# A change to a kernel

A Trainium2 kernel in raw Bass for eight cores. Each change is traced through the code before it is run; then its result is given, and at the end why.

## The inputs

From the reference program:

~~~python
D_MODEL = 1024
BATCH = 1
SEQ = 1024
DEPTH = 1
DN_HEADS = 8
DN_HEAD_DIM = 128
DN_WIDTH = DN_HEADS * DN_HEAD_DIM
DN_CONV = 4
DN_CHUNK = 64
SB_HEADS = 8
SB_HEAD_DIM = 128
SB_WIDTH = SB_HEADS * SB_HEAD_DIM
SB_BLOCK = 128
D_FF = 2816
FFN_CONV = 3
EPS = 1e-6
DN_QKV_END = 3 * DN_WIDTH
DN_A_END = DN_QKV_END + DN_HEADS
DN_B_END = DN_A_END + DN_HEADS
DN_G_END = DN_B_END + DN_WIDTH
SB_QKV_END = DN_G_END + 3 * SB_WIDTH
IN_WIDTH = SB_QKV_END + 2 * D_MODEL
SPLIT_IDX = (DN_QKV_END, DN_A_END, DN_B_END, DN_G_END, SB_QKV_END)
kernel_name = 'hybrid_gdn_stickbreak_convffn'
_drawn_inputs = setup_inputs
def setup_inputs(seed: int = 0) -> dict:
    key = jax.random.key(seed)
    ks = jax.random.split(key, 20)
    L = DEPTH
    nrm = lambda k, shape, fan_in: jax.random.normal(k, shape, jnp.float32) * (fan_in ** -0.5)
    gain = lambda k, shape: 1.0 + 0.02 * jax.random.normal(k, shape, jnp.float32)
    x = jax.random.normal(ks[0], (BATCH, SEQ, D_MODEL), jnp.float32)
    norm1_w = gain(ks[1], (L, D_MODEL))
    w_in = nrm(ks[2], (L, D_MODEL, IN_WIDTH), D_MODEL)
    dn_conv_w = nrm(ks[3], (L, DN_CONV, 3 * DN_WIDTH), DN_CONV)
    dn_A_log = jnp.log(jax.random.uniform(ks[4], (L, DN_HEADS), jnp.float32, 1.0, 16.0))
    dt = jnp.exp(jax.random.uniform(ks[5], (L, DN_HEADS), jnp.float32, np.log(1e-3), np.log(1e-1)))
    dn_dt_bias = dt + jnp.log(-jnp.expm1(-dt))
    dn_norm_w = gain(ks[6], (L, DN_HEAD_DIM))
    w_proj_dn = nrm(ks[7], (L, DN_WIDTH, D_MODEL), DN_WIDTH)
    w_proj_sb = nrm(ks[8], (L, SB_WIDTH, D_MODEL), SB_WIDTH)
    w_out = nrm(ks[9], (L, D_MODEL, D_MODEL), D_MODEL)
    norm2_w = gain(ks[10], (L, D_MODEL))
    ffn_w_up = nrm(ks[11], (L, D_MODEL, 2 * D_FF), D_MODEL)
    ffn_conv_w = nrm(ks[12], (L, FFN_CONV, 2 * D_FF), FFN_CONV)
    ffn_w_down = nrm(ks[13], (L, D_FF, D_MODEL), D_FF)
    norm_f_w = gain(ks[14], (D_MODEL,))
    return {'x': x, 'norm1_w': norm1_w, 'w_in': w_in, 'dn_conv_w': dn_conv_w,
            'dn_A_log': dn_A_log, 'dn_dt_bias': dn_dt_bias, 'dn_norm_w': dn_norm_w,
            'w_proj_dn': w_proj_dn, 'w_proj_sb': w_proj_sb, 'w_out': w_out,
            'norm2_w': norm2_w, 'ffn_w_up': ffn_w_up, 'ffn_conv_w': ffn_conv_w,
            'ffn_w_down': ffn_w_down, 'norm_f_w': norm_f_w}
def setup_inputs(seed=0):
    import zlib
    import numpy as np
    out = dict(_drawn_inputs(seed))
    spreads = {}
    factors = {'norm1_w': 3.724, 'dn_norm_w': 8.0, 'norm2_w': 12.62, 'norm_f_w': 8.264}
    for name, (base, spread) in spreads.items():
        noise = np.random.default_rng([zlib.crc32(name.encode()), seed]).standard_normal(out[name].shape)
        drawn = base * np.exp(spread * noise) if base else spread * noise
        out[name] = __import__('jax').numpy.asarray(drawn.astype(out[name].dtype))
    for name, factor in factors.items():
        out[name] = (out[name] * factor).astype(out[name].dtype)
    return out
~~~

## The kernel

This version passes the check below. Parts that the changes do not touch are left out, as marked.

~~~python
from contextlib import ExitStack
import numpy as np
import concourse.bass as bass
from concourse import mybir
P = 128
CORES = 8
F32 = mybir.dt.float32
F32R = mybir.dt.float32r
BF16 = mybir.dt.bfloat16
ALU = mybir.AluOpType
ACT = mybir.ActivationFunctionType
EPS = 1e-6
BIG = 1e30
HEADS = 8
HALF = 512
LEVELS = 7
FFN_TAPS = 3
DN_TAPS = 4
HALO = FFN_TAPS - 1
OWN = P + HALO
QOWN = OWN + DN_TAPS - 1
O0 = P - HALO
def numbered(names):
    return {name: i + 1 for i, name in enumerate(names)}
# ... lines 25 to 29 left out
DN_V, DN_K, SB_V, SB_K = range(4)
DN_Q, DN_G, SB_Q = range(3)
# ... lines 32 to 38 left out
PARTS = projection_parts()
# ... lines 40 to 42 left out
PART_SLOT = [t for t, parts in enumerate(PARTS_IN_SLOT) for _ in range(parts)]
HALF_DONE = {(u, half): t for (u, half, k), t in zip(PARTS, PART_SLOT) if k == 7}
OWN_DONE = {u: t for (u, half, k), t in zip(PARTS, PART_SLOT) if half is None}
CONV_START = {(u, half): HALF_DONE[u, half] + 1 for u in (DN_V, DN_K) for half in (0, 1)}
Q_CONV = max(OWN_DONE[DN_Q] + 1, CONV_START[DN_K, 1] + DN_TAPS)
def delta_steps():
# ... lines 49 to 52 left out
    for level in range(1, LEVELS):
        pe += [f"P{level}", f"X{level}", f"Y{level}"]
        act += [f"P{level}", f"K{level}"]
        dve += [f"X{level}", f"Y{level}"]
# ... lines 57 to 62 left out
    dve += ["no", "fo"]
    return numbered(pe), numbered(act), numbered(dve), numbered(pool)
D_PE, D_ACT, D_DVE, D_POOL = delta_steps()
SCANS = 4
A_PE = numbered(["v0", "v1", "z", "hz", "t1", "t0", "ht", "o"])
# ... lines 68 to 75 stand in the diff
    return h * len(table) + table[name]
def build(nc, x_t, norm1, w_frame, w_own, w_ab, conv, a_log, dt_bias, dn_norm, w_tail, norm2,
          ffn_conv, norm_f, out):
    KB, T = x_t.shape[1], x_t.shape[2]
    D = KB * P
    TB = T // P
    FB = ffn_conv.shape[1] // 2
    SCALE = float(P) ** -0.5
    OWN_FIRST = T - OWN
    HKEYS = T - P
# ... lines 86 to 90 left out
    DOWN_RING = 3
    DOWN_LAG = 2
    whole = ExitStack()
    with whole:
        def sem(name):
            return whole.enter_context(nc.semaphore(name))
        def sb(name, shape, dt=F32, ctx=whole):
            return ctx.enter_context(nc.sbuf_tensor(name, shape, dt))
        identf, ones = sb("identf", [P, P]), sb("ones", [P, P])
        identb = sb("identb", [P, P], BF16)
        eps, eps_q = sb("eps", [P, 1]), sb("eps_q", [P, 1])
        n1_own = sb("n1_own", [P, KB, QOWN])
        x_own = sb("x_own", [P, KB, OWN])
        rstd_rows = sb("rstd_rows", [P, T])
        o_dn, o_sb = sb("o_dn", [P, HEADS, OWN]), sb("o_sb", [P, HEADS, OWN])
        w_raw = [sb(f"w_raw{i}", [P, KB, P]) for i in (0, 1)]
        w_hi = [sb(f"w_hi{i}", [P, KB, P], F32R) for i in (0, 1)]
        w_lo = [sb(f"w_lo{i}", [P, KB, P], F32R) for i in (0, 1)]
        wo = [sb(f"wo{i}", [P, KB, P]) for i in range(OWN_RING)]
        scratch = sb("scratch", [P, KB, T])
        xs = [scratch[:, i, :] for i in range(KB)]
        X, Y, Y2, C0, C1, dec, vb, kd = xs
        Cs, Ys = [C0, C1], [Y, Y2]
        R = sb("R", [P, T // 2])
        ck, nk, nv, sig = (sb(n, [P, T]) for n in ("ck", "nk", "nv", "sig"))
        pre = sb("pre", [P, DN_TAPS - 1 + T])
        nsk, nsv = sb("nsk", [P, T]), sb("nsv", [P, T])
        sv = sb("sv", [P, TB, P])
        keep, beta = C1, X
        aT = sb("aT", [P, TB, OWN])
        hkeep, hbeta = C0[0:HALO, 0:HKEYS], Y2[0:HALO, 0:HKEYS]
        nq, eg = sb("nq", [P, 2 * P]), sb("eg", [P, 2 * P])
# ... lines 123 to 129 left out
        sums, logs, rows = sb("sums", [P, 2, TB]), sb("logs", [P, 2, TB]), sb("rows", [P, 3, TB])
        inv = sb("inv", [P, TB])
        G, BETA, NBEG, EGL, EGLAST = range(5)
        tab = sb("tab", [P, HEADS, 5, TB])
        cwt = sb("cwt", [P, HEADS, 3, DN_TAPS])
# ... lines 135 to 137 left out
        level_mask = sb("level_mask", [P, LEVELS, P], BF16)
        psum = whole.enter_context(nc.psum_tensor("psum", [P, 8, HALF], F32))
        gemm_bank = [psum[:, 0, :], psum[:, 1, :]]
        z_bank = psum[:, 2:4, :].rearrange("p b n -> p (b n)")
        z_pair = [psum[:, 2, :], psum[:, 3, :]]
# ... lines 143 to 152 stand in the diff
        conv_taps, q_taps = sem("conv_taps"), sem("q_taps")
        sigmoids, silus = sem("sigmoids"), sem("silus")
        delta_products, delta_act = sem("delta_products"), sem("delta_act")
        delta_vec, delta_pool = sem("delta_vec"), sem("delta_pool")
        attn_products, attn_act = sem("attn_products"), sem("attn_act")
        attn_vec, attn_pool = sem("attn_vec"), sem("attn_pool")
        gates_done, x_rstd = sem("gates_done"), sem("x_rstd")
        def chunk(n):
            return slice(n * P, (n + 1) * P)
        def halves(i):
            return slice(i * HALF, (i + 1) * HALF)
        def unit(h, u):
            return BIG_UNITS * h + u
        def own_unit(h, u):
            return OWN_UNITS * h + u
        def head_of(h, u):
            head = h - 1 if u == SB_K else h
            return head if 0 <= head < HEADS else None
# ... lines 171 to 177 stand in the diff
                sp.wait_ge(own_done, O - OWN_RING + 1)
            sp.dma_start(wo[O % OWN_RING][:, :, :], w_own[O]).then_inc(own_landed[O % OWN_RING], 16)
# ... lines 180 to 193 stand in the diff
                if head_of(h, u) is None:
                    continue
                U = unit(head_of(h, u), u) + 2
                if t == HALF_DONE[u, 1] + 1 and U < BIG_UNITS * HEADS:
                    made.append(U)
            return made
# ... lines 200 to 206 stand in the diff
                               start=(k == 0), stop=(k == KB - 1))
            if ks[-1] == KB - 1:
                mm.then_inc(own_done, 1)
        def first_tap(v, y, products, w, width, taps):
            v.scalar_tensor_tensor(out=y, in0=products, scalar=w[:, DN_TAPS - 1:DN_TAPS], in1=width,
                                   op0=ALU.mult, op1=ALU.mult).then_inc(taps, 1)
        def conv_tap(v, y, x, w, j, taps, value):
# ... lines 214 to 220 stand in the diff
                if half is None:
                    if u == DN_Q and h:
                        pe.wait_ge(attn_act, step(h - 1, A_ACT, "hbeta"))
# ... lines 224 to 244 stand in the diff
                if u in CONVOLVED and t == done + 5:
                    y, name, _ = CONVOLVED[u]
                    act.wait_ge(conv_taps, step(h, CONVS, f"{name}{half}3"))
                    if h or u == DN_K or half:
                        act.wait_ge(silus, silus_before(h, name, half))
                    act.activation(sig[:, halves(half)], y[:, halves(half)], ACT.Sigmoid).then_inc(sigmoids, 1)
            for u, done in OWN_DONE.items():
                O = own_unit(h, u)
                if u == DN_Q and t == Q_CONV + 4:
# ... lines 254 to 257 left out
                if u == DN_G and t == G_SIG:
                    act.wait_ge(own_read, O + 1)
                    act.wait_ge(silus, step(h, SILUS, "q"))
                    act.activation(sig_o[:, :], ng[h % 2][:, :], ACT.Sigmoid).then_inc(sigmoids, 1)
        G_SIG = max(OWN_DONE[DN_G] + 2, Q_CONV + 5)
# ... lines 263 to 266 left out
        def normed(v, dst, products, width, signal):
            v.tensor_tensor(dst, products, rstd_rows[:, T - width:T], ALU.mult).then_inc(signal, 1)
        def vec_project(v, h, t):
            for (u, half), done in HALF_DONE.items():
                head = head_of(h, u)
# ... lines 272 to 286 stand in the diff
                    dst = pre[:, DN_TAPS - 1 + half * HALF:DN_TAPS - 1 + (half + 1) * HALF]
                else:
# ... lines 289 to 295 stand in the diff
                    continue
                v.wait_ge(own_done, O + 1)
                if u == DN_Q:
                    first_tap(v, nq[:, O0:2 * P], own_bank(O, QOWN)[:, DN_TAPS - 1:QOWN], cwt[:, h, 0, :],
                              rstd_rows[:, T - OWN:T], q_taps)
                    if h:
                        v.wait_ge(q_taps, DN_TAPS * h)
                    normed(v, pre_q[:, :], own_bank(O, QOWN), QOWN, own_read)
# ... lines 304 to 309 left out
            for (u, half), first in CONV_START.items():
                y, name, row = CONVOLVED[u]
# ... lines 312 to 314 left out
                if j == 1:
                    v.wait_ge(gemm_read, 2 * unit(h, u) + half + 1)
# ... lines 317 to 320 left out
            if 1 <= j < DN_TAPS and h < HEADS:
                if j == 1:
                    v.wait_ge(own_read, own_unit(h, DN_Q) + 1)
# ... lines 324 to 359 left out
        def pe_delta(pe, h, t):
            def turn(i, bank, src):
                for q in range(4):
                    tr = pe.transpose(bank[:, chunk(q)], src[:, chunk(4 * i + q)], identf[:, :])
                tr.then_inc(delta_products, 1)
            def as_rows(bank, table, chunks):
                for q, n in enumerate(chunks):
                    tr = pe.transpose(bank[:, chunk(q)], table[:, n:n + 1].to_broadcast([P, P]), identf[:, :])
# ... lines 368 to 375 left out
            if t == 1:
# ... lines 377 to 380 left out
                for q in (0, 1):
                    tr = pe.transpose(dbank[0][:, chunk(q)], nq[:, chunk(q)], identf[:, :])
# ... lines 383 to 395 left out
            if t == 7:
                for i in (0, 1):
                    pe.wait_ge(delta_vec, step(h, D_DVE, f"D{i}"))
                    for q in range(4):
                        mm = pe.matmul(z_pair[i][:, chunk(q)], ck[:, chunk(4 * i + q)], ck[:, chunk(4 * i + q)],
                                       start=True, stop=True)
                    mm.then_inc(delta_products, 1)
            if t == 8:
                for n, cols in OWN_COLS.items():
                    mm = pe.matmul(dbank[0][:, 2 * P + cols.start:2 * P + cols.stop], ck[:, chunk(n)], nq[:, cols],
# ... lines 406 to 414 left out
            if part == 0:
# ... lines 416 to 420 left out
                for n in range(TB):
                    rows_, q = placed(n)
                    mm = pe.matmul(dbank[0][rows_, first(q)], Cs[level % 2][:, first(n)], y[:, second(n)], start=True, stop=True)
                mm.then_inc(delta_products, 1)
                for q in range(TB // 2):
                    tr = pe.transpose(dbank[1][:, chunk(q)], y[:, chunk(q)], identf[:, :])
                tr.then_inc(delta_products, 1)
            if part == 1:
                pe.wait_ge(delta_act, step(h, D_ACT, f"P{level}"))
                pe.wait_ge(delta_vec, step(h, D_DVE, f"X{level}"))
                for q in range(TB // 2):
                    mm = pe.matmul(dbank[1][:, chunk(q)], X[:, chunk(q)], R[:, chunk(q)], start=True, stop=True)
# ... lines 433 to 629 left out
        def pe_attn(pe, h, t):
            if t == V_SLOT:
                pe.wait_ge(gemm_read, 2 * unit(h, SB_V) + 2)
                pe.wait_ge(delta_vec, step(h, D_DVE, "L1"))
                for i in (0, 1):
                    for q in range(4):
                        tr = pe.transpose(z_pair[i][:, chunk(q)], nsv[:, chunk(4 * i + q)], identf[:, :])
                    tr.then_inc(attn_products, 1)
            if t == Z_SLOT:
# ... lines 639 to 643 left out
                pe.matmul(z_bank[:, T - P:T], identb[:, :], z_mask[:, :], start=False, stop=True,
                          skip_group_check=True).then_inc(attn_products, 1)
            if t == Z_SLOT + 4:
# ... lines 647 to 650 left out
                pe.matmul(z_bank[0:HALO, HKEYS - P:HKEYS], identb[:, O0:P], z_mask[:, :], start=False, stop=True,
                          skip_group_check=True).then_inc(attn_products, 1)
            for r, slot in SHARES_TURN.items():
                if t == slot:
                    pe.wait_ge(attn_pool, step(h, A_POOL, f"a{r}"))
                    for j in range(4 * r, 4 * r + 4):
                        tr = pe.transpose(side_bank[r][:, chunk(j % 4)], beta[:, chunk(j)], identf[:, :])
                    tr.then_inc(attn_products, 1)
            if t == HALO_SLOT + 8:
                pe.wait_ge(attn_pool, step(h, A_POOL, "ha"))
                pe.wait_ge(attn_act, step(h, A_ACT, "t0"))
                for j in range(HB):
                    tr = pe.transpose(t_bank[:, HALO * j:HALO * (j + 1)], hbeta[:, chunk(j)], identf[0:HALO, 0:HALO])
                tr.then_inc(attn_products, 1)
            if t == HALO_SLOT + 10:
                pe.wait_ge(attn_vec, step(h, A_DVE, "ht"))
                for j in range(TB):
                    mm = pe.matmul(ao_bank[:, 0:OWN], sv[:, j, :], aT[:, j, :], start=(j == 0), stop=(j == TB - 1))
# ... lines 669 to 693 left out
        def vec_attn(v, h, t):
            def scan(k, i, names):
# ... lines 696 to 701 left out
                v.tensor_tensor_scan(piece, piece, piece, k[:, first + w:first + w + 1] if i else 1.0,
                                     ALU.mult, ALU.bypass).then_inc(attn_vec, 1)
# ... lines 704 to 713 left out
        def pool_attn(pool, h, t):
            def shares(k, b, first, last):
                pool.tensor_tensor(b[:, first:last], b[:, first:last], k[:, first + 1:last + 1], ALU.mult).then_inc(attn_pool, 1)
            for r, done in ((1, SCANS // 2), (0, SCANS)):
                if t == Z_SLOT + done + 1 - r:
                    pool.wait_ge(attn_act, step(h, A_ACT, f"beta{r}"))
                    pool.wait_ge(attn_vec, step(h, A_DVE, f"scan{done - 1}"))
                    shares(keep, beta, r * HALF, min((r + 1) * HALF, T - 1))
# ... lines 722 to 725 left out
        LAST_SLOTS = HALF_DONE[SB_K, 1] + 2
        def first_slots(h):
            return LAST_SLOTS if h == HEADS - 1 else SLOTS
        frame_ctx = ExitStack()
        with frame_ctx:
# ... lines 731 to 760 stand in the diff
                    load_unit(sp, 0)
                    sp.dma_start(n1w, norm1).then_inc(c_norm, 16)
# ... lines 763 to 769 stand in the diff
                    sp.dma_start(al_b, a_log[0:1, :].to_broadcast([P, HEADS])).then_inc(c_small, 16)
                    sp.dma_start(dnw[:, :], dn_norm).then_inc(c_small, 16)
                    sp.dma_start(cwt[:, :, :, :], conv).then_inc(c_small, 16)
                    for u in range(OWN_UNITS):
                        load_own(sp, own_unit(0, u))
                    sp.dma_start(x_own[:, :, :], x_t[:, :, OWN_FIRST:T]).then_inc(x_own_in, 16)
                    for h in range(HEADS):
                        if h:
                            load_unit(sp, unit(h, DN_V))
                            load_unit(sp, unit(h, DN_K))
                            for u in range(OWN_UNITS):
                                load_own(sp, own_unit(h, u))
                        load_unit(sp, unit(h, SB_V))
                        load_unit(sp, unit(h, SB_K))
                    for g in range(OWN_RING):
                        load_own(sp, FIRST_GATE + g)
                    sp.wait_ge(x_own_in, 16)
                @block.gpsimd
                def _(pool):
# ... lines 789 to 792 left out
                        pool.wait_ge(masks, count[0])
                    g = nc.gpsimd
                    done(g.memset(ones[:, :], 1.0))
                    done(g.memset(eps[:, :], EPS))
                    done(g.memset(eps_q[:, :], EPS * P))
# ... lines 798 to 812 stand in the diff
                    done(g.memset(pos_mask[:, :], 0.0))
                    done(g.affine_select(out=pos_mask[:, :], in_=pos_mask[:, :], compare_op=ALU.is_gt,
                                         fill=BIG, base=0, pattern=[[-1, P]], channel_multiplier=1))
                    done(g.memset(neg_mask[:, :], 0.0))
                    done(g.affine_select(out=neg_mask[:, :], in_=neg_mask[:, :], compare_op=ALU.is_ge,
                                         fill=-BIG, base=0, pattern=[[1, P]], channel_multiplier=-1))
                    done(g.tensor_copy(identb[:, :], identf[:, :]))
# ... lines 820 to 833 left out
                    for h in range(-1, HEADS):
                        for t in range(first_slots(h)):
# ... lines 836 to 838 left out
                            if h < HEADS - 1:
                                pool_project(pool, h + 1, t)
                            for U in splits_at(h + 1, t):
                                split_lo(pool, U)
# ... lines 843 to 907 stand in the diff
                        for t in range(first_slots(h)):
                            pe_attn(pe, h, t)
                            pe_delta(pe, h, t)
                            pe_project(pe, h + 1, t, n1_hi, n1_lo)
                @block.scalar
                def _(act):
                    act.wait_ge(masks, 3)
                    def high_part(half, k):
                        act.wait_ge(x_landed[KB * half + k], 16)
# ... lines 917 to 947 stand in the diff
                        act.wait_ge(tab_dve, TAB_DVE["negabs"])
                        act.activation(t2, t1, ACT.Exp).then_inc(tab_act, 1)
                        act.activation(ea, al_b, ACT.Exp).then_inc(tab_act, 1)
                        act.wait_ge(tab_act, TAB_ACT["exp"])
                        act.activation(t3, t2, ACT.Ln, bias=ones[:, 0:1]).then_inc(tab_act, 1)
                    def decays():
                        act.wait_ge(tab_dve, TAB_DVE["left"])
                        act.activation(t2, tab[:, :, G, :], ACT.Exp).then_inc(tab_act, 1)
                        act.activation(tab[:, :, EGL, :], t1, ACT.Exp).then_inc(tab_act, 1)
                        act.activation(tab[:, :, EGLAST, :],
                                       sum_bank[:, 64:128].rearrange("p (h n) -> p h n", h=HEADS),
                                       ACT.Exp).then_inc(tab_act, 1)
                        act.activation(tab[:, :, BETA, :], ab[:, HEADS:, :], ACT.Sigmoid).then_inc(tab_act, 1)
# ... lines 961 to 968 left out
                    for h in range(HEADS):
                        for t in range(first_slots(h)):
# ... lines 971 to 974 left out
                            for U in splits_at(h + 1, t):
                                split_hi(act, U)
                @block.vector
                def _(v):
                    v.memset(nq[:, 0:O0], 0.0).then_inc(pads, 1)
                    v.memset(R[:, :], 0.0).then_inc(pads, 1)
                    v.memset(aT[:, TB - 1, 0:HALO], 0.0).then_inc(pads, 1)
                    def low_part(half, k):
                        v.wait_ge(n_hi, KB * half + k + 1)
# ... lines 984 to 1009 stand in the diff
                        v.wait_ge(tab_dve, TAB_DVE["y"])
                        v.tensor_scalar(t1, y_ab, -1.0, None, ALU.mult).then_inc(tab_dve, 1)
                        v.wait_ge(tab_dve, TAB_DVE["neg"])
                        v.tensor_tensor(t1, t1, y_ab, ALU.min).then_inc(tab_dve, 1)
                        v.wait_ge(tab_act, TAB_ACT["ln"])
                        v.scalar_tensor_tensor(out=y_ab, in0=y_ab, scalar=0.0, in1=t3, op0=ALU.max,
                                               op1=ALU.add).then_inc(tab_dve, 1)
                        v.wait_ge(tab_dve, TAB_DVE["softplus"])
                        v.scalar_tensor_tensor(out=gstep.rearrange("p (h n) -> p h n", h=HEADS), in0=y_ab, scalar=-1.0,
                                               in1=ea.unsqueeze(2).to_broadcast([P, HEADS, TB]), op0=ALU.mult,
                                               op1=ALU.mult).then_inc(tab_dve, 1)
                    def decay_sums():
                        v.wait_ge(ab_sum, 4)
                        v.tensor_copy(tab[:, :, G, :], sum_bank[:, 0:64].rearrange("p (h n) -> p h n", h=HEADS)).then_inc(tab_dve, 1)
                        v.wait_ge(tab_dve, TAB_DVE["G"])
# ... lines 1025 to 1041 stand in the diff
                            decay_sums()
                        if t == SUMS_SLOT + 2:
                            v.wait_ge(tab_act, TAB_ACT["beta"])
                            v.scalar_tensor_tensor(out=tab[:, :, NBEG, :], in0=tab[:, :, BETA, :], scalar=-1.0, in1=t2,
                                                   op0=ALU.mult, op1=ALU.mult).then_inc(tab_dve, 1)
# ... lines 1047 to 1052 left out
        with tail_ctx:
# ... lines 1054 to 1112 left out
            with nc.Block() as block:
# ... lines 1114 to 1152 left out
                def _(pe):
                    def tail_unit(q, src, ks=range(KB), r=None):
# ... lines 1155 to 1157 left out
                        for k in ks:
                            mm = pe.matmul(tail_bank(q)[:, 0:OWN], w[:, k, :], src[:, k, :], start=(k == 0), stop=(k == KB - 1))
                        if ks[-1] == KB - 1:
                            mm.then_inc(tail_units, 1)
                    def down(f):
                        terms = ((a_hi, d_hi, a_high, down_hi), (a_hi, d_lo, a_high, down_lo), (a_lo, d_hi, a_low, down_hi))
                        for j, (a, w, a_made, w_made) in enumerate(terms):
# ... lines 1165 to 1167 left out
                            for i in (0, 1):
                                mm = pe.matmul(dbank[i], a[f % DOWN_RING][:, :], columns[:, halves(i)], start=(f == 0 and j == 0),
# ... lines 1170 to 1197 left out
                    def sum_squares(i, width, bank):
                        pe.wait_ge(sq_done, i + 1)
                        pe.matmul(bank[:, 0:width], ones[:, :], sq2[i % 2][:, 0:width], start=(i % KB == 0),
                                  stop=(i % KB == KB - 1)).then_inc(sq_summed, 1)
# ... lines 1202 to 1311 left out
    tokens, width = x.shape
# ... lines 1313 to 1337 left out
    width, dn = HEADS * P, 3 * HEADS * P
    ab = dn + 2 * HEADS
# ... lines 1340 to 1366 left out
~~~

## The check

Each version is built for the chip and then run in the instruction-level simulator with its race detector on. The run must end, and the outputs must be finite and agree with the reference within bounds. A version can fail by a data race, a semaphore race, a deadlock, NaN or inf, wrong values, a read of memory that it has not written, or a refusal by the build. The simulator fills memory that was never written with NaN and refuses most reads of bytes that still belong to an earlier tile. The race detector takes semaphore waits and drains, with what follows from them, as order. Queue order serves between TensorE's matmuls and transposes, except in the row-tile case below; on another engine it does not order a compute instruction's write after an earlier compute instruction's read, whatever the distance. It also counts as data races, when nothing orders them, two engines on one PSUM bank and 32-partition quadrant, reads included; two matmuls from different row tiles of one tiling mode into one bank and quadrant; and two Pool instructions in which different Q7 cores both read or both write the same 16 partitions, the cores being counted from each operand's start partition. A wait on an engine's compute instruction covers its earlier compute instructions. Most reads of SBUF or PSUM bytes last written under another tensor's name are refused, padding included.

## Change 1, to the kernel above

~~~diff
--- before.py
+++ after.py
@@ -68,8 +68,8 @@
 A_ACT = numbered(["v0", "v1", "keep1", "keep0", "beta1", "beta0", "hkeep", "hbeta", "t1", "t0", "o"])
 A_DVE = numbered([f"scan{i}" for i in range(SCANS)] + [f"hscan{i}" for i in range(SCANS)] + ["ht"])
 A_POOL = numbered(["a1", "a0", "ha"])
-TAB_DVE = numbered(["wlow", "side", "ab", "y", "neg", "negabs", "softplus", "step", "G", "left", "nbeg"])
-TAB_ACT = numbered(["whigh", "exp", "ea", "ln", "eg", "egl", "eglast", "beta"])
+TAB_DVE = numbered(["wab", "ab", "y", "neg", "negabs", "softplus", "step", "G", "left", "nbeg"])
+TAB_ACT = numbered(["exp", "ea", "ln", "eg", "egl", "eglast", "beta"])
 SILUS = numbered(["v0", "v1", "k0", "k1", "q", "g"])
 CONVS = numbered([f"{name}{j}" for name in ("v0", "v1", "k0", "k1") for j in range(DN_TAPS)])
 def step(h, table, name):
@@ -143,10 +143,17 @@
         t_bank, ao_bank = psum[:, 4, :], psum[:, 5, :]
         side_bank = [t_bank, ao_bank]
         dbank = [psum[:, 6, :], psum[:, 7, :]]
+        FIRST_ORDER = [(0, 0), (1, 0), (0, 1), (1, 1)]
+        def frame_bank(U, half):
+            return z_pair[U] if U < 2 and half else gemm_bank[U if U < 2 else half]
+        def frames_done(U, half):
+            return FIRST_ORDER.index((U, half)) + 1 if U < 2 else 2 * U + half + 1
         def own_bank(O, width):
+            if O < 2:
+                return dbank[O][:, 0:width]
             return (z_pair if O < OWN_UNITS * HEADS else gemm_bank)[O % 2][:, 0:width]
         raw_landed = [sem(f"raw_landed{i}") for i in (0, 1)]
-        hi_split, lo_split = sem("hi_split"), sem("lo_split")
+        hi_split, first_lo, lo_split = sem("hi_split"), sem("first_lo"), sem("lo_split")
         gemm_halves, gemm_read = sem("gemm_halves"), sem("gemm_read")
         own_landed = [sem(f"own_landed{i}") for i in range(OWN_RING)]
         own_done, own_read = sem("own_done"), sem("own_read")
@@ -171,7 +178,7 @@
         def load_unit(sp, U):
             if U >= 2:
                 sp.wait_ge(hi_split, U - 1)
-                sp.wait_ge(lo_split, U - 1)
+                sp.wait_ge(*lo_done(U - 2))
             sp.dma_start(w_raw[U % 2][:, :, :], w_frame[U]).then_inc(raw_landed[U % 2], 16)
         def load_own(sp, O):
             if O >= OWN_RING:
@@ -180,14 +187,16 @@
         def split_hi(act, U):
             act.wait_ge(raw_landed[U % 2], 16 * (U // 2 + 1))
             if U >= 2:
-                act.wait_ge(gemm_halves, 2 * U - 2)
+                act.wait_ge(gemm_halves, frames_done(U - 2, 1))
             act.activation(w_hi[U % 2][:, :, :], w_raw[U % 2][:, :, :], ACT.Copy).then_inc(hi_split, 1)
+        def lo_done(U):
+            return (lo_split, U) if U else (first_lo, 1)
         def split_lo(pool, U):
             pool.wait_ge(hi_split, U + 1)
             if U >= 2:
-                pool.wait_ge(gemm_halves, 2 * U - 2)
+                pool.wait_ge(gemm_halves, frames_done(U - 2, 1))
             pool.tensor_tensor(w_lo[U % 2][:, :, :], w_raw[U % 2][:, :, :],
-                               w_hi[U % 2][:, :, :].bitcast(F32), ALU.subtract).then_inc(lo_split, 1)
+                               w_hi[U % 2][:, :, :].bitcast(F32), ALU.subtract).then_inc(lo_done(U)[0], 1)
         def splits_at(h, t):
             made = []
             for u in range(BIG_UNITS):
@@ -200,7 +209,11 @@
         def own_products(pe, O, width, act_rows, ks=range(8)):
             if ks[0] == 0:
                 pe.wait_ge(own_landed[O % OWN_RING], 16 * (O // OWN_RING + 1))
-                if O >= 2:
+                if O < 2:
+                    pe.wait_ge(x_rstd, O + 1)
+                elif O == 2:
+                    pe.wait_ge(gemm_read, 2)
+                else:
                     pe.wait_ge(own_read, O - 1)
             for k in ks:
                 mm = pe.matmul(own_bank(O, width), wo[O % OWN_RING][:, k, :], act_rows[:, k, QOWN - width:QOWN],
@@ -214,7 +227,13 @@
             v.wait_ge(taps, value - 1)
             v.scalar_tensor_tensor(out=y, in0=x, scalar=w[:, DN_TAPS - 1 - j:DN_TAPS - j], in1=y,
                                    op0=ALU.mult, op1=ALU.add).then_inc(taps, 1)
-        def pe_project(pe, h, t, n1_hi, n1_lo, rows_wait=None, between=None):
+        def frame_part(pe, U, half, k, n1_hi, n1_lo):
+            for j, (w, a) in enumerate(((w_hi, n1_hi), (w_hi, n1_lo), (w_lo, n1_hi))):
+                mm = pe.matmul(frame_bank(U, half), w[U % 2][:, k, :], a[:, k, halves(half)],
+                               start=(k == 0 and j == 0), stop=(k == KB - 1 and j == 2))
+            if k == KB - 1:
+                mm.then_inc(gemm_halves, 1)
+        def pe_project(pe, h, t, n1_hi, n1_lo):
             for (u, half, k), slot in zip(PARTS, PART_SLOT):
                 if slot != t or head_of(h, u if half is not None else DN_V) is None:
                     continue
@@ -224,21 +243,14 @@
                     own_products(pe, own_unit(h, u), QOWN if u == DN_Q else OWN, n1_own)
                     continue
                 U = unit(head_of(h, u), u)
+                if U < 2:
+                    continue
                 if k == 0:
                     if half == 0:
                         pe.wait_ge(hi_split, U + 1)
-                        pe.wait_ge(lo_split, U + 1)
-                    if U:
-                        pe.wait_ge(gemm_read, 2 * U + half - 1)
-                if rows_wait is not None and U == 0:
-                    rows_wait(pe, half, k)
-                for j, (w, a) in enumerate(((w_hi, n1_hi), (w_hi, n1_lo), (w_lo, n1_hi))):
-                    mm = pe.matmul(gemm_bank[half], w[U % 2][:, k, :], a[:, k, halves(half)],
-                                   start=(k == 0 and j == 0), stop=(k == KB - 1 and j == 2))
-                if k == KB - 1:
-                    mm.then_inc(gemm_halves, 1)
-                if between is not None:
-                    between(u, KB * half + k)
+                        pe.wait_ge(*lo_done(U))
+                    pe.wait_ge(gemm_read, 2 * U + half - 1)
+                frame_part(pe, U, half, k, n1_hi, n1_lo)
         CONVOLVED = {DN_V: (nv, "v", 2), DN_K: (nk, "k", 1)}
         def act_project(act, h, t):
             for (u, half), done in HALF_DONE.items():
@@ -272,15 +284,15 @@
                 if t != done + 1 or head is None:
                     continue
                 U = unit(head, u)
-                v.wait_ge(gemm_halves, 2 * U + half + 1)
-                if U == 0:
+                v.wait_ge(gemm_halves, frames_done(U, half))
+                if U < 2:
                     v.wait_ge(x_rstd, half + 1)
                 if u in CONVOLVED:
                     y, name, row = CONVOLVED[u]
                     if h and half == 0:
                         v.wait_ge(*((delta_products, step(h - 1, D_PE, "v1")) if u == DN_V else
                                     (delta_act, step(h - 1, D_ACT, "ck"))))
-                    first_tap(v, y[:, halves(half)], gemm_bank[half], cwt[:, h, row, :], rstd_rows[:, halves(half)],
+                    first_tap(v, y[:, halves(half)], frame_bank(U, half), cwt[:, h, row, :], rstd_rows[:, halves(half)],
                               conv_taps)
                     if half == 0 and (h or u == DN_K):
                         v.wait_ge(conv_taps, step(h, CONVS, "v13") if u == DN_K else step(h - 1, CONVS, "k13"))
@@ -289,7 +301,7 @@
                     if head:
                         v.wait_ge(attn_products, step(head - 1, A_PE, "v1" if u == SB_V else "hz"))
                     dst = (nsv if u == SB_V else nsk)[:, halves(half)]
-                v.tensor_tensor(dst, gemm_bank[half], rstd_rows[:, halves(half)], ALU.mult).then_inc(gemm_read, 1)
+                v.tensor_tensor(dst, frame_bank(U, half), rstd_rows[:, halves(half)], ALU.mult).then_inc(gemm_read, 1)
             for u, done in OWN_DONE.items():
                 O = own_unit(h, u)
                 if t != done + 1 or h == HEADS:
@@ -731,30 +743,34 @@
             n1_hi = sb("n1_hi", [P, KB, T], F32R, frame_ctx)
             n1_lo = sb("n1_lo", [P, KB, T], F32R, frame_ctx)
             square_rows = [nk[:, :], nsk[:, :], nsv[:, :], sv[:, :, :].rearrange("p n c -> p (n c)")]
-            ab_rows = kd[0:4 * HEADS, :]
+            ab_rows = nsv[:, :]
             rstd = ck[:, 552:560]
             AB = 2 * HEADS
             wab = ck[:, 0:KB * AB].rearrange("p (k n) -> p k n", k=KB)
-            wab_parts = sb("wab_parts", [P, KB, 2 * AB], F32R, frame_ctx)
+            GROUP = 4
+            wab_normed = sb("wab_normed", [P, KB, 2 * AB], F32, frame_ctx)
+            std = ck[:, 544:552]
             dt_b, al_b = ck[:, 512:520], ck[:, 520:528]
             ea, n1w = ck[:, 528:536], ck[:, 536:544]
             y_ab, t1, t2, t3 = (nsk[:, 64 * i:64 * i + 64].rearrange("p (h n) -> p h n", h=HEADS) for i in range(4))
             gstep = nsk[:, 256:320]
             ab = nsk[:, 320:448].rearrange("p (c n) -> p c n", n=TB)
-            ab_bank, sum_bank = psum[:, 4, 0:TB * 2 * AB], psum[:, 5, 0:P]
-            SUMS_LAG, FACTORS_AFTER = 3, KB + 7
+            ab_bank, sum_bank = psum[:, 4:6, :].rearrange("p b n -> p (b n)"), psum[:, 5, 0:P]
             AB_TURN = HALF_DONE[DN_K, 1] + 2
             SUMS_SLOT = AB_TURN + 6
-            ab_sides = ab_bank.rearrange("p (n r c) -> p r c n", n=TB, r=2)
+            ab_groups = ab_bank.rearrange("p (n g c) -> p c n g", n=TB, g=4)
             c_norm, c_small, x_own_in, masks = sem("c_norm"), sem("c_small"), sem("x_own_in"), sem("masks")
             x_landed = [sem(f"x_landed{n}") for n in range(2 * KB)]
-            x_sq_act, x_sq_pool, x_ss = sem("x_sq_act"), sem("x_sq_pool"), sem("x_ss")
-            x_std, x_std_cols, x_inv = sem("x_std"), sem("x_std_cols"), sem("x_inv")
+            x_sq, x_sum, x_ss = sem("x_sq"), sem("x_sum"), sem("x_ss")
+            x_std, x_inv = sem("x_std"), sem("x_inv")
             x_rows, ab_read = sem("x_rows"), sem("ab_read")
+            GROUP_SUMS = KB - KB // GROUP
+            def sums_before(half, k):
+                return GROUP_SUMS * half + k - 1 - k // GROUP
             n_hi, n_lo, n_own = sem("n_hi"), sem("n_lo"), sem("n_own")
             ab_sum, tab_act, tab_dve, pads = sem("ab_sum"), sem("tab_act"), sem("tab_dve"), sem("pads")
             def squares(k):
-                return square_rows[k % 4][:, halves(k // 4)]
+                return square_rows[k // 2][:, halves(k % 2)]
             with nc.Block() as block:
                 @block.sync
                 def _(sp):
@@ -763,7 +779,7 @@
                     for half in (0, 1):
                         for k in range(KB):
                             sp.dma_start(xs[k][:, halves(half)], x_t[:, k, halves(half)]).then_inc(x_landed[KB * half + k], 16)
-                            if half == 1 and k == 1:
+                            if half == 0 and k == 3:
                                 load_unit(sp, 1)
                     sp.dma_start(wab, w_ab).then_inc(c_small, 16)
                     sp.dma_start(dt_b, dt_bias[0:1, :].to_broadcast([P, HEADS])).then_inc(c_small, 16)
@@ -798,15 +814,6 @@
                     done(g.memset(identf[:, :], 0.0))
                     done(g.affine_select(out=identf[:, :], in_=identf[:, :], compare_op=ALU.not_equal,
                                          fill=1.0, base=0, pattern=[[-1, P]], channel_multiplier=1))
-                    def row_squares(half):
-                        for k in range(1, KB, 2):
-                            pool.wait_ge(x_landed[KB * half + k], 16)
-                            if half:
-                                pool.wait_ge(x_ss, k + 1)
-                            pool.tensor_tensor(squares(k), xs[k][:, halves(half)], xs[k][:, halves(half)],
-                                               ALU.mult).then_inc(x_sq_pool, 1)
-                    row_squares(0)
-                    row_squares(1)
                     split_lo(pool, 1)
                     done(g.affine_select(out=tri[:, :], in_=ones[:, :], compare_op=ALU.is_ge,
                                          fill=0.0, base=0, pattern=[[1, P]], channel_multiplier=-1))
@@ -843,65 +850,55 @@
                 @block.tensor
                 def _(pe):
                     pe.wait_ge(masks, 5)
-                    def sum_squares(half, k):
-                        if k % 2:
-                            pe.wait_ge(x_sq_pool, KB // 2 * half + k // 2 + 1)
-                        else:
-                            pe.wait_ge(x_sq_act, KB // 2 * half + k // 2 + 1)
-                        pe.matmul(dbank[half], ones[:, :], squares(k), start=(k == 0), stop=(k == KB - 1)).then_inc(x_ss, 1)
-                    def std_columns(half):
-                        pe.wait_ge(x_std, half + 1)
+                    def sum_squares(half, g):
+                        pe.wait_ge(x_sum, sums_before(half, GROUP * (g + 1) - 1) + 1)
                         for n in range(4):
-                            tr = pe.transpose(z_pair[half][:, chunk(n)], rstd_rows[:, chunk(4 * half + n)], identf[:, :])
-                        tr.then_inc(x_std_cols, 1)
+                            mm = pe.matmul(dbank[half][:, 2 * n:2 * n + 2], squares(GROUP * g)[:, chunk(n)], ones[:, 0:2],
+                                           start=(g == 0 and n == 0), stop=(g == KB // GROUP - 1 and n == 3), skip_group_check=True)
+                        mm.then_inc(x_ss, 1)
                     def token_factors(half):
                         pe.wait_ge(x_inv, half + 1)
                         for n in range(4):
-                            tr = pe.transpose(z_pair[half][:, chunk(n)],
+                            tr = pe.transpose(dbank[half][:, chunk(n)],
                                               rstd[:, 4 * half + n:4 * half + n + 1].to_broadcast([P, P]), identf[:, :])
                         tr.then_inc(x_rows, 1)
-                    SUMS_AFTER = {i: [i - SUMS_LAG] for i in range(SUMS_LAG, 2 * KB + SUMS_LAG)}
-                    def between(u, i):
-                        if u == DN_V:
-                            j = i
-                        elif u == DN_K:
-                            j = i + 2 * KB
-                        else:
-                            return
-                        for n in SUMS_AFTER.get(j, []):
-                            sum_squares(n // KB, n % KB)
-                        for half in (0, 1):
-                            if j == KB * (half + 1) + SUMS_LAG + 2:
-                                std_columns(half)
-                            if j == KB * (half + 1) + SUMS_LAG + 4:
-                                token_factors(half)
-                        if u != DN_K:
-                            return
-                        if i == 0:
-                            pe.wait_ge(tab_dve, TAB_DVE["wlow"])
-                        half, k = i // KB, i % KB
-                        pe.matmul(side_bank[half][0:2 * AB, :], wab_parts[:, k, :], n1_hi[:, k, halves(half)],
-                                  start=(k == 0), stop=False)
-                        mm = pe.matmul(side_bank[half][0:AB, :], wab_parts[:, k, 0:AB], n1_lo[:, k, halves(half)],
-                                       start=False, stop=(k == KB - 1))
-                        if k == KB - 1:
-                            mm.then_inc(ab_sum, 1)
-                    def rows_wait(pe, half, k):
-                        pe.wait_ge(n_lo, KB * half + k + 1)
+                    def ab_products(half):
+                        if half == 0:
+                            pe.wait_ge(tab_dve, TAB_DVE["wab"])
+                        for i in range(KB // 4):
+                            for c in range(4):
+                                k = 4 * i + c
+                                mm = pe.matmul(side_bank[half][2 * AB * c:2 * AB * (c + 1), :], wab_normed[:, k, :], xs[k][:, halves(half)],
+                                               start=(i == 0), stop=(i == KB // 4 - 1))
+                        mm.then_inc(ab_sum, 1)
+                    SUMS_AFTER = {(1, 0, 2): (0, 0), (0, 1, 1): (0, 1), (1, 1, 1): (1, 0), (1, 1, 6): (1, 1)}
+                    FACTORS_AFTER = (0, 1, 7)
+                    for U, half in FIRST_ORDER:
+                        if half == 0:
+                            pe.wait_ge(hi_split, U + 1)
+                            pe.wait_ge(*lo_done(U))
+                        for k in range(KB):
+                            pe.wait_ge(n_lo, KB * half + k + 1)
+                            frame_part(pe, U, half, k, n1_hi, n1_lo)
+                            if (U, half, k) in SUMS_AFTER:
+                                sum_squares(*SUMS_AFTER[U, half, k])
+                            if (U, half, k) == FACTORS_AFTER:
+                                token_factors(0)
+                    for half in (0, 1):
+                        ab_products(half)
+                    token_factors(1)
+                    pe.wait_ge(n_own, 1)
                     for t in range(SLOTS):
-                        pe_project(pe, 0, t, n1_hi, n1_lo, rows_wait, between)
+                        pe_project(pe, 0, t, n1_hi, n1_lo)
                         if t == AB_TURN:
                             pe.wait_ge(ab_read, 2)
                             for n in range(TB):
-                                tr = pe.transpose(ab_bank[:, 2 * AB * n:2 * AB * (n + 1)], ab_rows[:, chunk(n)],
-                                                  identf[0:2 * AB, 0:2 * AB])
+                                tr = pe.transpose(ab_bank[:, chunk(n)], ab_rows[:, chunk(n)], identf[:, :])
                             tr.then_inc(ab_sum, 1)
                         if t == SUMS_SLOT:
                             pe.wait_ge(tab_dve, TAB_DVE["step"])
                             pe.matmul(sum_bank[:, 0:64], tri[:, :], gstep, start=True, stop=True)
                             pe.matmul(sum_bank[:, 64:128], ones[:, :], gstep, start=True, stop=True).then_inc(ab_sum, 1)
-                        if t == OWN_DONE[DN_Q] - 1:
-                            pe.wait_ge(n_own, 1)
                     pe.wait_ge(tab_dve, TAB_DVE["nbeg"])
                     pe.wait_ge(tab_act, TAB_ACT["beta"])
                     for h in range(HEADS):
@@ -917,31 +914,33 @@
                         act.activation(n1_hi[:, k, halves(half)], xs[k][:, halves(half)], ACT.Copy,
                                        scale=n1w[:, k:k + 1]).then_inc(n_hi, 1)
                     def row_squares(half, k):
-                        if half:
-                            act.wait_ge(x_ss, k + 1)
-                        act.activation(squares(k), xs[k][:, halves(half)], ACT.Square).then_inc(x_sq_act, 1)
+                        if half and k % GROUP:
+                            act.wait_ge(x_sum, sums_before(0, k) + 1)
+                        elif half:
+                            act.wait_ge(x_ss, k // GROUP + 1)
+                        act.activation(squares(k), xs[k][:, halves(half)], ACT.Square).then_inc(x_sq, 1)
                     def roots(half):
-                        act.wait_ge(x_ss, KB * half + KB)
-                        act.activation(rstd_rows[:, halves(half)], dbank[half], ACT.Sqrt,
+                        act.wait_ge(x_ss, 2 * half + 2)
+                        act.activation(std[:, 4 * half:4 * half + 4],
+                                       dbank[half][:, 0:8].rearrange("p (n c) -> p n c", c=2)[:, :, 0], ACT.Sqrt,
                                        bias=eps[:, :], scale=1.0 / D).then_inc(x_std, 1)
                     def factor_rows(half):
                         act.wait_ge(x_rows, half + 1)
-                        act.activation(rstd_rows[:, halves(half)], z_pair[half], ACT.Copy).then_inc(x_rstd, 1)
+                        act.activation(rstd_rows[:, halves(half)], dbank[half], ACT.Copy).then_inc(x_rstd, 1)
                     act.activation(inv[:, 0:1], eps[:, :], ACT.Copy)
                     split_hi(act, 0)
                     act.wait_ge(c_norm, 16)
-                    for half in (0, 1):
-                        for k in range(KB):
-                            high_part(half, k)
-                            if (half, k) == (1, 3):
-                                split_hi(act, 1)
-                            if k % 2 == 0:
-                                row_squares(half, k)
-                            if (half, k) == (1, 6):
-                                roots(0)
+                    SQUARES_LAG = 2
+                    for i in range(2 * KB + SQUARES_LAG):
+                        if i < 2 * KB:
+                            high_part(i // KB, i % KB)
+                        if i == 5:
+                            split_hi(act, 1)
+                        if i >= SQUARES_LAG:
+                            row_squares((i - SQUARES_LAG) // KB, (i - SQUARES_LAG) % KB)
+                        if i == KB + 6:
+                            roots(0)
                     factor_rows(0)
-                    act.wait_ge(c_small, 16 * 5)
-                    act.activation(wab_parts[:, :, 0:AB], wab, ACT.Copy).then_inc(tab_act, 1)
                     roots(1)
                     factor_rows(1)
                     def softplus():
@@ -984,26 +983,36 @@
                         v.scalar_tensor_tensor(out=n1_lo[:, k, halves(half)], in0=xs[k][:, halves(half)], scalar=n1w[:, k:k + 1],
                                                in1=n1_hi[:, k, halves(half)].bitcast(F32), op0=ALU.mult,
                                                op1=ALU.subtract).then_inc(n_lo, 1)
+                    def add_squares(half, k):
+                        v.wait_ge(x_sq, KB * half + k + 1)
+                        if k % GROUP > 1:
+                            v.wait_ge(x_sum, sums_before(half, k))
+                        total = squares(k - k % GROUP)
+                        v.tensor_tensor(total, total, squares(k), ALU.add).then_inc(x_sum, 1)
                     def factors(half):
-                        v.wait_ge(x_std_cols, half + 1)
-                        v.reciprocal(rstd[:, 4 * half:4 * half + 4],
-                                     z_pair[half].rearrange("p (n c) -> p n c", n=4)[:, :, 0]).then_inc(x_inv, 1)
+                        v.wait_ge(x_std, half + 1)
+                        v.reciprocal(rstd[:, 4 * half:4 * half + 4], std[:, 4 * half:4 * half + 4]).then_inc(x_inv, 1)
                     split_lo(v, 0)
                     v.wait_ge(c_norm, 16)
+                    ADDS_AFTER = {5: [1], 6: [2], 7: [3], 9: [5], 10: [6], 11: [7], 13: [KB + 1], 14: [KB + 2],
+                                  15: [KB + 3, KB + 5, KB + 6, KB + 7]}
                     for i in range(2 * KB):
                         low_part(i // KB, i % KB)
-                        if i == FACTORS_AFTER:
+                        for n in ADDS_AFTER.get(i, []):
+                            add_squares(n // KB, n % KB)
+                        if i == KB + 6:
                             factors(0)
-                    v.wait_ge(tab_act, TAB_ACT["whigh"])
-                    v.tensor_tensor(wab_parts[:, :, AB:2 * AB], wab, wab_parts[:, :, 0:AB].bitcast(F32),
-                                    ALU.subtract).then_inc(tab_dve, 1)
+                    v.tensor_tensor(n1_own[:, :, :], scratch[:, :, T - QOWN:T],
+                                    n1w.unsqueeze(2).to_broadcast([P, KB, QOWN]), ALU.mult).then_inc(n_own, 1)
+                    v.memset(wab_normed[:, :, AB:2 * AB], 0.0)
+                    v.wait_ge(c_small, 16 * 5)
+                    v.tensor_tensor(wab_normed[:, :, 0:AB], wab, n1w.unsqueeze(2).to_broadcast([P, KB, AB]),
+                                    ALU.mult).then_inc(tab_dve, 1)
                     v.memset(pre[:, 0:DN_TAPS - 1], 0.0).then_inc(pads, 1)
                     v.wait_ge(c_small, 16 * 5)
                     def decay_steps():
                         v.wait_ge(ab_sum, 3)
-                        v.tensor_copy(ab, ab_sides[:, 0]).then_inc(tab_dve, 1)
-                        v.wait_ge(tab_dve, TAB_DVE["side"])
-                        v.tensor_tensor(ab, ab, ab_sides[:, 1], ALU.add).then_inc(tab_dve, 1)
+                        v.tensor_reduce(ab, ab_groups[:, 0:AB], mybir.AxisListType.X, ALU.add).then_inc(tab_dve, 1)
                         v.wait_ge(tab_dve, TAB_DVE["ab"])
                         v.tensor_tensor(y_ab, ab[:, 0:HEADS, :], dt_b.unsqueeze(2).to_broadcast([P, HEADS, TB]),
                                         ALU.add).then_inc(tab_dve, 1)
@@ -1025,17 +1034,14 @@
                         v.tensor_tensor(t1, sum_bank[:, 64:128].rearrange("p (h n) -> p h n", h=HEADS),
                                         tab[:, :, G, :], ALU.subtract).then_inc(tab_dve, 1)
                     for t in range(SLOTS):
-                        for half in (0, 1):
-                            if t == HALF_DONE[DN_K, half] + 1:
-                                v.wait_ge(ab_sum, half + 1)
-                                v.tensor_tensor(ab_rows[:, halves(half)], side_bank[half][0:2 * AB, :],
-                                                rstd_rows[0:2 * AB, halves(half)], ALU.mult).then_inc(ab_read, 1)
                         vec_project(v, 0, t)
                         if t == HALF_DONE[DN_V, 0] + 1:
                             factors(1)
-                        if t == HALF_DONE[DN_V, 1] + 1:
-                            v.tensor_tensor(n1_own[:, :, :], scratch[:, :, T - QOWN:T],
-                                            n1w.unsqueeze(2).to_broadcast([P, KB, QOWN]), ALU.mult).then_inc(n_own, 1)
+                        if t == HALF_DONE[DN_K, 0] + 1:
+                            for half in (0, 1):
+                                v.wait_ge(ab_sum, half + 1)
+                                v.tensor_tensor(ab_rows[:, halves(half)], side_bank[half], rstd_rows[:, halves(half)],
+                                                ALU.mult).then_inc(ab_read, 1)
                         if t == AB_TURN + 1:
                             decay_steps()
                         if t == SUMS_SLOT + 1:
~~~

### Trace

1. Hunks in order.
- Tables: `TAB_DVE` loses `wlow` and `side` and gains `wab`. `TAB_ACT` loses `whigh`.
- `FIRST_ORDER`, `frame_bank`, `frames_done`: units 0 and 1 use banks 0, 1, 2 and 3. `own_bank` puts O=0,1 in banks 6 and 7. New semaphore `first_lo`.
- `load_unit`, `split_hi`, `split_lo`: waits restated.
- `own_products`: new waits for O=0,1,2.
- `frame_part` split out of `pe_project`, which skips U<2.
- `vec_project`: new bank and counts.
- Frame setup: `ab_rows` moves to `nsv`, `std` sits in `ck`, `wab_normed` is F32, `ab_bank` spans banks 4 and 5.
- Sync: unit 1 loads earlier. Pool: its squares are removed.
- PE: grouped square sums, fp32 `ab_products`, new prologue.
- ACT: all squares, delayed by two. DVE: additions, earlier `n1_own`, `wab_normed`, one reduce, later `ab_rows`.

2. Frame counts. PE finishes (0,0),(1,0),(0,1),(1,1), so `gemm_halves` is 1,2,3,4. DVE waits `frames_done`: (0,0)=1, (0,1)=3, (1,0)=2, (1,1)=4. All match. DVE's `gemm_read` is 1 after (0,0), 2 after (0,1), 3 after (1,0), 4 after (1,1). U=2 half 0 writes bank 0 and waits 2·2+0-1=3. Half 1 writes bank 1, last read by (1,0), and waits 4. Both are covered.

3. Weight buffers. Split of U=2 waits `frames_done(0,1)`=3, after both halves of U=0. U=3 waits 4. U=4 waits 6, the old formula. `load_unit(2)` waits `hi_split` 1 and `first_lo` 1; U=3 waits `hi_split` 2 and `lo_split` 1; U=4 waits 3 and 2. DVE alone increments `first_lo` (`split_lo(v, 0)`), while the printed Pool splits increment `lo_split` from U=1. The counts name distinct increments.

4. Square buffers. k=0,1 lie in `nk`, 2,3 in `nsk`, 4,5 in `nsv`, 6,7 in `sv`. Half 0 additions give `x_sum` 1..6 for k=1,2,3,5,6,7. For k=2 `sums_before` is 1, k=3 gives 2, k=6 gives 4, k=7 gives 5; half 1 gives 7,8,10,11. Each equals the additions already made. `sum_squares(0,0)` waits 3, (0,1) waits 6, (1,0) waits 9, (1,1) waits 12, which is the total.
Could ACT overwrite a half 0 square too soon? `row_squares(1,0)` waits `x_ss` 1, (1,4) waits 2; (1,1) waits `x_sum` 1, (1,5) waits 4, (1,7) waits 6. Each names the reader of that slot.

5. Is there a cycle? ACT i=10 needs `x_ss` 1. PE gives it after (1,0,2), needing `hi_split` 2 (ACT i=5), Pool's `lo_split` 1, and `x_sum` 3. That addition is DVE i=7, needing `x_sq` 4 from ACT i=5. ACT i=14 needs `x_ss` 2: PE (0,1,1) needs `n_lo` 10 and `x_sum` 6, from DVE i=11, which needs `x_sq` 8 from ACT i=9. DVE i=14 waits `x_std` 1, issued by ACT at i=14 in `roots(0)`. DVE i=15 adds (1,7) with `x_sq` 16, from ACT i=17, whose wait is `x_sum` 6. No back edge appears.

6. The rest of the prologue. `token_factors(0)` after (0,1,7) waits `x_inv` 1 from DVE i=14. ACT `roots(1)` waits `x_ss` 4, after (1,1,6). `ab_products(0)` waits `tab_dve` 1, which DVE reaches before its slots. `token_factors(1)` waits `x_inv` 2. DVE must first do U=0 half 0, needing `gemm_halves` 1 and `x_rstd` 1, both earlier than this PE point. `n_own` 1 is also earlier on DVE. The chain ends.

7. PSUM sums. `sum_squares` writes eight columns of `dbank[half]`; only g=0,n=0 has `start`. The Trainium skill's PSUM page says `first_mm` clears the bits of the whole bank over the written quadrants, and later unflagged writes overwrite clear elements and add to set ones. n=1..3 of g=0 overwrite, and all of g=1 adds. M=128 puts tokens on partitions, so `std` and `rstd` are token columns and the broadcast transposes yield rows. ACT reads the bank before `x_std`; PE rewrites it only after `x_inv`. There is no collision.

8. `ab_products`. Outputs at partitions 0, 32, 64, 96 with M=32 fill one quadrant each; K=128 keeps one row tile. Both operands are F32. Each quadrant's `start` clears only its own bits. k=0,4 go to c=0 and k=3,7 to c=3. Columns 16..31 of each weight group are the memset zeros, covered by PE's wait on the later `wab` increment. `ab_rows` becomes 128×1024; eight 128-column transposes exactly fill banks 4 and 5. `p (n g c) -> p c n g` gives c=32, sliced to 16, and reducing g gives [P,16,8], the shape of `ab`. The sum equals w·n1·x times rstd.

9. Removed ACT wait on `c_small`: is `al_b` still ordered? ACT reads it after waiting `negabs`, and DVE waited 80 before that. `wab` also follows `c_small` on DVE. Both close.

10. `nsv` as `ab_rows`. Earlier squares there are finished before `ab_sum`, since PE issues `ab_products` after them. Later, SB_V's DVE write to `nsv` must follow the PE transposes at `AB_TURN`. It waits on SB_V half 0 of `gemm_halves`; this covers the transposes if that half ends at least one slot after `AB_TURN`. The slot list is left out. Sixteen DN_K parts precede, and SB_V needs eight parts for a half, so such a gap is plausible but not provable.
`nk`: first tap of U=1 half 0 overwrites squares last read by `sum_squares(1,0)`. DVE's preceding `factors(1)` waited `x_std` 2, reached after `x_ss` 4. Closed.

11. Own banks. O=0 waits `x_rstd` 1 and O=1 waits 2, after ACT's copies of banks 6 and 7. O=2 enters bank 2 after `gemm_read` 2, the read of (0,1). O=3 uses bank 3, whose (1,1) was read at `gemm_read` 4, already waited for by U=2 half 1. Does delta of head 0 overwrite bank 7 before DVE reads O=1? PE waits `nbeg` before the head loop, a DVE instruction at slot `HALF_DONE[DN_K,1]+10`. It covers the O=1 read if DN_G ends before then; its slot is left out.

12. DVE's `ab_rows` uses `rstd_rows` of both halves; DN_V half 1 earlier waited `x_rstd` 2. `wab_normed` has the byte size of `wab_parts`, 1024 per partition. `xs` is landed, because `n_lo` follows `n_hi` and `x_landed`. PE's `tri` read still follows its Pool wait if U=2 starts before `SUMS_SLOT`.

13. No printed line shows a fault. The riskiest new access is the reuse of `nsv` for `ab_rows`; the `gemm_halves` wait of SB_V closes it given the slot gap. Bank 7 for O=1 comes next, closed by `nbeg`. The forecast is that the version passes, with residual doubt in the omitted slot tables.

Verdict before the run: it passes the check (chance of passing: 83 in 100).

### Result

The version passed the check. It also gave the right result on a Trainium2 chip.

## Why change 1 passed

A near version failed with a semaphore race:

~~~text
SemaphoreRace: Pool (I-234) increments semaphore 103:lo_split from 1 to 2 and is not ordered after PE (I-647)'s wait for it >= 1, which can be met by DVE (I-5844) (incremented it to 1) and also by this update: on hardware the wait may pass after either.
~~~

From that version to this one:

~~~diff
--- before.py
+++ after.py
@@ -154,5 +154,5 @@
             return (z_pair if O < OWN_UNITS * HEADS else gemm_bank)[O % 2][:, 0:width]
         raw_landed = [sem(f"raw_landed{i}") for i in (0, 1)]
-        hi_split, lo_split = sem("hi_split"), sem("lo_split")
+        hi_split, first_lo, lo_split = sem("hi_split"), sem("first_lo"), sem("lo_split")
         gemm_halves, gemm_read = sem("gemm_halves"), sem("gemm_read")
         own_landed = [sem(f"own_landed{i}") for i in range(OWN_RING)]
@@ -179,5 +179,5 @@
             if U >= 2:
                 sp.wait_ge(hi_split, U - 1)
-                sp.wait_ge(lo_split, U - 1)
+                sp.wait_ge(*lo_done(U - 2))
             sp.dma_start(w_raw[U % 2][:, :, :], w_frame[U]).then_inc(raw_landed[U % 2], 16)
         def load_own(sp, O):
@@ -190,4 +190,6 @@
                 act.wait_ge(gemm_halves, frames_done(U - 2, 1))
             act.activation(w_hi[U % 2][:, :, :], w_raw[U % 2][:, :, :], ACT.Copy).then_inc(hi_split, 1)
+        def lo_done(U):
+            return (lo_split, U) if U else (first_lo, 1)
         def split_lo(pool, U):
             pool.wait_ge(hi_split, U + 1)
@@ -195,5 +197,5 @@
                 pool.wait_ge(gemm_halves, frames_done(U - 2, 1))
             pool.tensor_tensor(w_lo[U % 2][:, :, :], w_raw[U % 2][:, :, :],
-                               w_hi[U % 2][:, :, :].bitcast(F32), ALU.subtract).then_inc(lo_split, 1)
+                               w_hi[U % 2][:, :, :].bitcast(F32), ALU.subtract).then_inc(lo_done(U)[0], 1)
         def splits_at(h, t):
             made = []
@@ -247,5 +249,5 @@
                     if half == 0:
                         pe.wait_ge(hi_split, U + 1)
-                        pe.wait_ge(lo_split, U + 1)
+                        pe.wait_ge(*lo_done(U))
                     pe.wait_ge(gemm_read, 2 * U + half - 1)
                 frame_part(pe, U, half, k, n1_hi, n1_lo)
@@ -875,5 +877,5 @@
                         if half == 0:
                             pe.wait_ge(hi_split, U + 1)
-                            pe.wait_ge(lo_split, U + 1)
+                            pe.wait_ge(*lo_done(U))
                         for k in range(KB):
                             pe.wait_ge(n_lo, KB * half + k + 1)
~~~

Unit 0 gets its low split from DVE (`split_lo(v, 0)`), and every later unit gets it from Pool. The easiest break is that both engines count on one semaphore.

The rule comes from the message: an increment that a wait did not count, but that could meet it in place of a counted one, must be ordered after the wait or after the increments that the wait counted. In the near version `lo_split` took both. PE's `pe.wait_ge(lo_split, U + 1)` for unit 0 needs 1, and Pool's split of unit 1 also counts there. Pool waits only for `hi_split` 2, which ACT reaches at i=5 without any wait on PE or DVE. On a chip PE could therefore pass this wait on Pool's count before DVE has finished `w_lo[0]`, though its next wait, for `n_lo`, still holds the read behind DVE; not run on a chip.

Before the change, the same two engines shared `lo_split` safely. Pool ran `row_squares(1)` first, waiting `x_ss` up to 8, and PE raises `x_ss` only after its wait for unit 0. The change removes those squares and also moves `split_hi(act, 1)` ahead of ACT's own `x_ss` waits, which had ordered `hi_split` 2 in the same way; with both gone, that order is lost.

`lo_done` repairs this by returning `(first_lo, 1)` for unit 0 and `(lo_split, U)` after it. DVE alone raises `first_lo` and Pool alone raises `lo_split`. The unit 0 wait in the PE prologue and the reload wait in `load_unit(2)` then each have one possible source, and later counts shift down by one.

The trace in hindsight. The forecast was right. Step 3 decided the main risk: "DVE alone increments `first_lo`", with Pool raising `lo_split` from U=1. It recorded this but did not link it to the removed Pool squares, and the last step ranked `nsv` and bank 7 as riskier.

One label in step 1 is wrong in part: "later `ab_rows`" holds only for half 0, which moves behind `vec_project` in its slot, while half 1 moves earlier, from slot `HALF_DONE[DN_K, 1] + 1` to `HALF_DONE[DN_K, 0] + 1`. Nothing in the forecast rests on it. The `x_sum` waits 3, 6, 9, 12 and the `gemm_halves` waits 1, 3, 2, 4 recount correctly.

Steps 10 and 11 rested on the omitted slot tables, and step 12 on an "if" about U=2. The pass settles for the checker the `nsv` reuse, the bank 7 reuse and the `tri` read; the correct chip result is one observation and proves no ordering.

To carry over. When a change removes work from an engine, check which waits went with it and whether they ordered that engine's increment of a semaphore shared with another engine; here the Pool squares' `x_ss` waits did so, and a semaphore per incrementing engine replaced them.
